# A change to a kernel

A Trainium2 kernel in raw Bass. Each change is traced through the code before it is run; then its result is given, and at the end why.

## The inputs

From the reference program:

~~~python
D_MODEL = 1024
BATCH = 1
SEQ = 512
DEPTH = 1
CHUNK = 64
N_LEFT_CHUNKS = 8
BAND = (N_LEFT_CHUNKS + 1) * CHUNK
D_MIX = D_MODEL
D_ATTN = D_MIX // 2
HEAD_DIM = 64
N_HEADS = D_ATTN // HEAD_DIM
D_POOL = D_MIX - D_ATTN
POOL_WINDOWS = (2, 4, 8, 16)
N_POOL_GROUPS = len(POOL_WINDOWS)
POOL_GROUP_DIM = D_POOL // N_POOL_GROUPS
REL_CLIP = 128
N_REL = 2 * REL_CLIP + 1
D_FF = 2816
D_IN = 3 * D_ATTN + D_POOL
EPS = 1e-6
NEG_INF = -1e30
N_DIFF_HEADS = 4
DIFF_HEAD_DIM = 64
DIFF_V_DIM = 2 * DIFF_HEAD_DIM
DIFF_WIDTH = N_DIFF_HEADS * DIFF_V_DIM
N_MLSTM_HEADS = 4
MLSTM_QK_DIM = 64
MLSTM_V_DIM = 128
MLSTM_WIDTH = N_MLSTM_HEADS * MLSTM_V_DIM
MIX_WIDTH = DIFF_WIDTH + MLSTM_WIDTH
CONV_WIDTH = 4
Q_BLOCK = 128
D_FF_2 = 4 * D_MODEL
ROPE_THETA = 10000.0
IN_WIDTH = sum(IN_SIZES)
IN_OFFSETS = tuple(int(o) for o in np.cumsum(IN_SIZES)[:-1])
CONV_CH = 2 * N_MLSTM_HEADS * MLSTM_QK_DIM
_drawn_inputs = setup_inputs
def setup_inputs(seed=0):
    out = dict(first_inputs(seed))
    for name, value in second_inputs(seed + 1).items():
        if name != "x":
            out[name + "_2"] = value
    return out
def setup_inputs(seed=0):
    import zlib
    import numpy as np
    out = dict(_drawn_inputs(seed))
    spreads = {}
    factors = {'q_norm': 4.405, 'k_norm': 4.821, 'conv_b_2': 8.0, 'b_igate_2': 8.0, 'lambda_k2_2': 6.17}
    for name, (base, spread) in spreads.items():
        noise = np.random.default_rng([zlib.crc32(name.encode()), seed]).standard_normal(out[name].shape)
        drawn = base * np.exp(spread * noise) if base else spread * noise
        out[name] = __import__('jax').numpy.asarray(drawn.astype(out[name].dtype))
    for name, factor in factors.items():
        out[name] = (out[name] * factor).astype(out[name].dtype)
    return out
~~~

## The kernel

This version passes the check below. Parts that the changes do not touch are left out, as marked.

~~~python
from contextlib import ExitStack
import numpy as np
import concourse.bass as bass
from concourse import mybir
ALU = mybir.AluOpType
ACT = mybir.ActivationFunctionType
F32 = mybir.dt.float32
F32R = mybir.dt.float32r
P = 128
S = 512
TT = S // P
D = 1024
# ... lines 13 to 30 left out
C_IDENT, C_FLIP, C_SWAP, C_HSUM, C_ONES, C_MASKT, C_CAUSAL = (128 * i for i in range(7))
C_HROW = 7 * 128
C_COS, C_SIN = C_HROW, C_HROW + 512
C_SEL4 = C_HROW + 1024
C_POOL = C_SEL4 + 512
C_ALL = C_POOL + 64
def shape_constants():
# ... lines 38 to 42 left out
    c[partner, C_SWAP + p] = 1.0
# ... lines 44 to 69 left out
BLK, NBLK = numbered([
# ... lines 71 to 73 left out
    ("gate", 1), ("dqk", 8), ("dv", 4), ("mqk", 4), ("mv", 4), ("mo", 4), ("out2", 8),
    ("f3_up0", HALF), ("f3_dn0", 2 * DT), ("f3_up1", HALF), ("f3_dn1", 2 * DT)])
RES, NRES = numbered([
# ... lines 77 to 79 left out
    ("gate", 1), ("dqk", 8), ("dv", 4), ("mqk", 4), ("mv", 4), ("mo", 4), ("out2", 8),
# ... lines 81 to 94 left out
def build(nc, t):
    with ExitStack() as ctx:
        def sb(name, shape, dt=F32, stack=ctx):
            return stack.enter_context(nc.sbuf_tensor(name, shape, dt))
        def sem(name):
            return ctx.enter_context(nc.semaphore(name))
# ... lines 101 to 104 left out
        over = []
        for r in range(3):
            with ExitStack() as s:
                over.append(sb(f"region{r}_f32", [P, 16, S], F32, s))
# ... lines 109 to 115 left out
        const = sb("const", [P, C_ALL])
# ... lines 117 to 148 left out
        rel_back = sb("rel_back", [HEADS, REL_ROW])
        with ExitStack() as s:
            ff_z = sb("ff_z", [P, 2, S], F32, s)
            ff_t = sb("ff_t", [P, 2, S], F32, s)
            with ExitStack() as s2:
                ff_u = sb("ff_u", [P, 2, S], F32, s2)
                ff_s = sb("ff_s", [P, 2, S], F32, s2)
                y_tmp = sb("y_tmp", [P, 2, S], F32, s2)
            with ExitStack() as s2:
                f3_rest = sb("f3_rest", [P, DT, S], F32R, s2)
        with ExitStack() as s:
            u_pad = sb("u_pad", [P, 4, PAD + S], F32, s)
            win = sb("win", [P, 2, PAD + S], F32, s)
            with ExitStack() as s2:
                head_sq = sb("head_sq", [P, 2, S], F32, s2)
                head_select = sb("head_select", [P, 2 * S], F32R, s2)
                head_rows = sb("head_rows", [P, S], F32R, s2)
            with ExitStack() as s2:
                a_s = sb("a_s", [P, 2, S], F32, s2)
                a_p = sb("a_p", [P, 3, S], F32, s2)
                bias = sb("bias", [P, 4, S], F32, s2)
                a_min = sb("a_min", [P, 4 * HEADS], F32, s2)
                a_sum = sb("a_sum", [P, 4 * HEADS], F32, s2)
                a_rec = sb("a_rec", [P, 4 * HEADS], F32, s2)
                a_full, a_bc = sq, sq_sum
        with ExitStack() as s:
            max_rows = sb("max_rows", [P, S], F32R, s)
            rstd_rows = sb("rstd_rows", [P, S], F32R, s)
            select4 = sb("select4", [P, TT * P], F32R, s)
            gate_col = sb("gate_col", [P, 2, TT, MH], F32, s)
            a_col, comb_col = gate_col[:, 0, :, :], gate_col[:, 1, :, :]
            floor_col = sb("floor_col", [P, TT, MH], F32, s)
            m_ss = sb("m_ss", [P, MH * TT], F32, s)
            m_dn = sb("m_dn", [P, MH * TT], F32, s)
            m_fac = sb("m_fac", [P, MH * TT], F32, s)
            with ExitStack() as s2:
# ... lines 185 to 191 stand in the diff
                d_mask = sq_sum[:, 0, :]
                d_min = sb("d_min", [P, 32], F32, s2)
                d_sum = sb("d_sum", [P, 32], F32, s2)
                d_rec = sb("d_rec", [P, 32], F32, s2)
                d_lam = sb("d_lam", [P, 16], F32, s2)
                c_acc = sb("c_acc", [P, 4, S], F32, s2)
            with ExitStack() as s2:
                m_e = sb("m_e", [P, 3, S], F32, s2)
                m_dm = sb("m_dm", [P, 2, TT, P], F32, s2)
                m_num = sb("m_num", [P, MH, 2, 2 * MV], F32, s2)
                m_tok = sb("m_tok", [P, 2, TT, P], F32, s2)
                m_sqs = sq[:].rearrange("p a (b n) -> p (a b) n", n=P)
                m_full = m_e
                d_full = m_tok[:].rearrange("p a b n -> p a (b n)")
        x_tok = over[2][:, 0:8, :].rearrange("p a b -> p (a b)").rearrange("p (t d) -> p t d", t=TT)
        qk_raw = over[2][:, 8:16, :]
        by_token = lambda a: a.rearrange("p a b -> p (a b)").rearrange("p (t d) -> p t d", t=TT)
        mixed = by_token(over[2][:, 0:8, :])
        x_turn = by_token(over[2][:, 8:16, :])
        x_rows = by_token(x[:, 0:8, :])
        post_row = const[:, C_COS:C_COS + D]
        square_row = sq[:].rearrange("p a b -> p (a b)")
        out_row = sq_sum[:].rearrange("p a b -> p (a b)")
        def x_bank(n):
            return bank[2 + n % 6]
        def f3_half(t, c):
            return over[1][:, (12 if c else 4) + t, :]
        def f3_out(t, c):
            return over[1][:, (8 if c else 0) + t, :]
        def f3_in(k):
            return (part[1][:, k, :], part[1][:, 8 + k, :]) if k < 4 else (f3_rest[:, k - 4, :], f3_rest[:, k, :])
        def out2_bank(c, t):
            return bank[(6, 7, 1, 0)[t] if c else t]
        def f3_bank(c, t):
            return bank[(RES["f3_dn0"] + t) % BANKS if c else 4 + t]
        o_diff = over[1][:, 4:8, :]
# ... lines 228 to 230 left out
        plain = over[2][:, 8:13, :].rearrange("p a b -> p (a b)").rearrange("p (b n) -> p b n", n=P)
# ... lines 232 to 239 left out
        mv_plain = over[2][:].rearrange("p a b -> p (a b)")[:, 0:TT * MH * MV].rearrange("p (k h c) -> p k h c", k=TT, h=MH)
        def weight_of(u):
            return over[2][:, 8 + u % WSLOTS, 0:S - u % TT * P]
        def num_bank(h, j):
            return (6, 7, 1)[(2 * h + j // 2) % 3]
        bank = [ctx.enter_context(nc.psum_tensor(f"bank{i}", [P, S], F32)) for i in range(8)]
# ... lines 246 to 253 left out
        acc_ready, acc_free = sem("acc_ready"), sem("acc_free")
# ... lines 255 to 269 left out
        w_dram = {n: t[n][0] for n in ("ffn1_w_gate", "ffn1_w_up", "ffn1_w_down", "w_in", "w_out",
                                       "ffn2_w_gate", "ffn2_w_up", "ffn2_w_down", "w_in_2", "w_out_2",
                                       "w_up_2", "w_down_2")}
        w_dram = {n: a.rearrange("(k p) n -> p k n", p=P) for n, a in w_dram.items()}
        CI = lambda c, n=P, rows=P: const[0:rows, c:c + n]
# ... lines 275 to 280 left out
        def free_bank(pe, r, it=None, step=0):
# ... lines 282 to 286 left out
        def block_ready(pe, b, it=None, step=0):
# ... lines 288 to 296 left out
        def w_tiles(b, width=P):
            hi, lo = w_high[b % RING], w_low[b % RING]
            return (hi[:].rearrange("p (k n) -> p k n", n=width), lo[:].rearrange("p (k n) -> p k n", n=width))
        def fetch(sp, b, src, it=None, step=0, width=P):
            if it is not None:
                sp.wait_ge(w_used, it * step + (b - RING + 1))
            elif b >= RING:
                sp.wait_ge(w_used, b - RING + 1)
            dst = w_raw[b % RING][:].rearrange("p (k n) -> p k n", n=width)
            nk = src.shape[1]
            sp.dma_start(dst[:, 0:nk, :], src).then_inc(landed[b % RING], 16)
        def sp_up(sp, name, mats, ht0, tiles):
            per = RING // len(mats)
            def turn(it):
                q = 0
                for j in range(per):
                    for m in mats:
# ... lines 314 to 317 left out
                        if it is None:
                            src = w_dram[m][:, :, (ht0 + j) * P:(ht0 + j + 1) * P]
                        else:
                            src = w_dram[m][:, :, bass.ds(it * (per * P) + (ht0 + j) * P, P)]
                        fetch(sp, b, src, it, RING)
                        q += 1
            first = 1 if BLK[name] == 0 else 0
            if first:
                turn(None)
                sp.dma_start(const[:, P:C_ALL], t["const"][:, P:C_ALL]).then_inc(const_in, 16)
            with sp.Fori(first, tiles // per) as it:
                turn(it)
        def sp_down(sp, name, m, k0, nk):
            pieces = [(min(k, k0 + nk - 8), 8) for k in range(k0, k0 + nk, 8)]
            per = RING // len(pieces)
            with sp.Fori(0, DT // per) as it:
                q = 0
                for j in range(per):
                    for k, n in pieces:
                        fetch(sp, BLK[name] + q, w_dram[m][:, k:k + n, bass.ds(it * (per * P) + j * P, P)], it, RING)
                        q += 1
        def sp_cols(sp, name, m, tiles, col0):
            for j in range(tiles):
                fetch(sp, BLK[name] + j, w_dram[m][:, :, col0 + j * P:col0 + (j + 1) * P])
        def sp_rows(sp, name, m, col0):
            for j in range(4):
                fetch(sp, BLK[name] + j, w_dram[m][:, 2 * j:2 * j + 2, col0:col0 + S], width=S)
        def sp_half(sp, name, m, c, k0, blocks):
            for j in range(blocks):
                fetch(sp, BLK[name] + blocks * c + j, w_dram[m][:, k0 + 2 * j:k0 + 2 * j + 2, c * S:(c + 1) * S], width=S)
        out_stored, x_spilled, y_final = sem("out_stored"), sem("x_spilled"), sem("out_part_ready")
        x_returned = [sem(f"x_returned{c}") for c in range(4)]
        x_spill = nc.dram_tensor("x_spill", [P, TT, D], F32).ap()
        rel_pad_dram = nc.dram_tensor("rel_padded_rows", [HEADS, REL_ROW], F32).ap()
        rel_rep_dram = nc.dram_tensor("rel_repeated_rows", [P, HEADS * REL_ROW], F32).ap()
        y_sq, h_stat, h_std, h_rec, h_bc, qk_full_ready = (sem(n) for n in (
            "head_sq_ready", "head_stat_added", "head_std_ready", "head_rstd_ready", "head_bc_ready",
            "qk_full_ready"))
        h_turned, h_rows_hi, h_rows_lo = sem("head_rstd_turned"), sem("head_rows_hi"), sem("head_rows_lo")
        e_rturned, e_rows_hi, e_rows_lo = sem("d_rstd_turned"), sem("d_rows_hi"), sem("d_rows_lo")
        select_made, select4_made = sem("head_select_made"), sem("select4_made")
        a_score, a_biased, a_exp, a_turned, a_thi, a_tlo, a_weighed, a_ohi, a_olo = (sem(n) for n in (
            "scores_ready", "scores_biased", "exp_ready", "probs_turned", "turned_hi",
            "turned_lo", "values_weighed", "head_out_hi", "head_out_lo"))
        a_recip, a_spread, a_spread_out, a_normed = sem("sums_inverted"), sem("inverses_spread"), sem("inverses_copied"), sem("head_out_normed")
        far_copied = sem("far_copied")
        pool_done, pd_hi, pd_lo = sem("pooled"), sem("pooled_hi"), sem("pooled_lo")
        x_scaled = sem("x_scaled")
        g_abs, g_exp, g_ln, g_rows, g_turn, g_cols = (sem(n) for n in (
            "gate_abs", "gate_exp", "gate_ln", "gate_rows_ready", "gate_turned", "gate_cols_ready"))
# ... lines 368 to 374 stand in the diff
                                    "turned_kept", "out_ready", "sq_ready", "out_copied", "stat_added",
                                    "variance_ready", "std_ready", "rstd_ready", "bc_ready", "normed", "normed_hi", "normed_lo"))
        c_sum, c_tanh, c_act, c_hi, c_lo, mo_tanh = (sem(n) for n in (
            "conv_ready", "conv_tanh", "conv_silu", "conv_hi", "conv_lo", "gate_o_tanh"))
        mv_ready = sem("mv_ready")
        m_bc, m_score, m_diag, m_exp, m_prod, m_pv, m_floor, m_nsq, m_ncp, m_var, m_std, m_scaled, m_turned, m_norm, m_hi, m_lo = (
            sem("m_" + n) for n in ("rows_spread", "scores_ready", "diag_ready", "exp_ready", "weights_ready", "values_added", "floor_ready", "num_sq_ready",
                                    "num_copied", "variance_ready", "std_ready", "num_scaled", "num_turned",
                                    "normed", "normed_hi", "normed_lo"))
        block = ctx.enter_context(nc.Block())
        @block.sync
        def _(sp):
            sp.dma_start(const[:, 0:P], t["const"][:, 0:P]).then_inc(ident_in, 16)
            for c in range(4):
                cols = slice(2 * P * c, 2 * P * (c + 1))
                sp.dma_start(x_tok[:, :, cols], t["x"][0].rearrange("(t p) d -> p t d", p=P)[:, :, cols]).then_inc(x_in[c], 16)
                if c == 0:
                    fetch(sp, 0, w_dram["ffn1_w_gate"][:, :, 0:P])
            fetch(sp, 1, w_dram["ffn1_w_up"][:, :, 0:P])
            sp_up(sp, "f1_up0", ("ffn1_w_gate", "ffn1_w_up"), 0, HALF)
            sp_down(sp, "f1_dn0", "ffn1_w_down", 0, HALF)
            sp_up(sp, "f1_up1", ("ffn1_w_gate", "ffn1_w_up"), HALF, FT - HALF)
            sp_down(sp, "f1_dn1", "ffn1_w_down", HALF, FT - HALF)
            sp_cols(sp, "qk", "w_in", 8, 0)
            sp_rows(sp, "v", "w_in", S * 2)
            for j in range(4):
                fetch(sp, BLK["u"] + j, w_dram["w_in"][:, :, 3 * S + (3 - j) * P:3 * S + (4 - j) * P])
            fetch(sp, BLK["poolw"], t["pool_w"][0].rearrange("g c d -> c g d"))
            sp_cols(sp, "out1", "w_out", 8, 0)
            sp.wait_ge(qk_full_ready, 8)
            sp.dma_start(const[:, C_COS:C_COS + 2 * S], t["const"][:, C_ALL:]).then_inc(rope_in_sem, 16)
            sp_up(sp, "f2_up0", ("ffn2_w_gate", "ffn2_w_up"), 0, HALF)
            sp_down(sp, "f2_dn0", "ffn2_w_down", 0, HALF)
            sp_up(sp, "f2_up1", ("ffn2_w_gate", "ffn2_w_up"), HALF, FT - HALF)
            sp_down(sp, "f2_dn1", "ffn2_w_down", HALF, FT - HALF)
            b = BLK["gate"]
            sp.wait_ge(w_used, b - RING + 1)
            gw = w_raw[b % RING][:].rearrange("p (k n) -> p k n", n=P)
# ... lines 413 to 420 stand in the diff
                src = t[name][0].copy()
                return bass.AP(src.tensor, src.offset, [[0, P], [1, D]])
            sp.wait_ge(r_full, 8)
            sp.dma_start(post_row, row("norm_mix_post_2")).then_inc(rows_in, 16)
            sp_cols(sp, "mo", "w_in_2", 4, 2560)
            sp_half(sp, "out2", "w_out_2", 0, 0, 4)
            sp.wait_ge(e_biased, 8 * DH)
            sp.dma_start(out_row, row("norm_mlp_post_2")).then_inc(rows_in, 16)
            sp_half(sp, "out2", "w_out_2", 1, 0, 4)
            sp_up(sp, "f3_up0", ("w_up_2",), 0, HALF)
            for c in range(2):
                sp_half(sp, "f3_dn0", "w_down_2", c, 0, 8)
            sp_up(sp, "f3_up1", ("w_up_2",), HALF, HALF)
            for c in range(2):
                sp_half(sp, "f3_dn1", "w_down_2", c, HALF, 8)
            for i in range(2 * TT):
                t_, c = i // 2, 1 - i % 2
                sp.wait_ge(y_final, i + 1)
                sp.dma_start(t["out"][0][t_ * P:(t_ + 1) * P, c * S:(c + 1) * S],
                             x_rows[:, t_, c * S:(c + 1) * S]).then_inc(out_stored, 16)
            sp.wait_ge(out_stored, 16 * 2 * TT)
        SMALL = []
        @block.scalar
        def _(act):
            def load(dst, src):
                SMALL.append(1)
                with nc.allow_non_contiguous_dma("small vectors, once"):
                    act.dma_start(dst, src).then_inc(small_in, 16)
            def column(v):
                return v.rearrange("(n p) -> p n", p=P)
            act.dma_start(rel_rows[:], t["rel_bias"][0]).then_inc(rel_in, 16)
            with nc.allow_non_contiguous_dma("small vectors, once"):
                act.dma_start(gains[:, 0, :], column(t[GAINS[0]][0])).then_inc(gain_in, 16)
            smalls = [(gains[:, i + 1, :], column(t[n][0])) for i, n in enumerate(GAINS[1:])]
            smalls += [(qk_gain[64 * half:64 * half + 64, i:i + 1], t[n].rearrange("a d -> d a"))
                       for i, n in enumerate(("q_norm", "k_norm")) for half in range(2)]
            smalls += [(pool_gain[:], column(t["pool_scale"][0]))]
# ... lines 458 to 570 left out
            def ffn(f, hid):
# ... lines 572 to 574 left out
                def each(n):
                    if f == 1 and n == 0:
                        act.wait_ge(small_in, 16 * len(SMALL))
                        act.wait_ge(const_in, 16)
                        act.copy(ones_r[:], CI(C_ONES)).then_inc(ev_hi, 1)
# ... lines 580 to 590 left out
            def bias_load(h):
                if h >= 4:
                    act.wait_ge(a_biased, 2 * TT * (h // 2 - 1))
                for row0, width in ((0, 192), (64, 256)):
                    at = REL_ROW * h + P - 1 - row0
                    first = rel_rep_dram[row0:row0 + 1, at:at + 1].copy()
                    skew = bass.AP(first.tensor, first.offset, [[HEADS * REL_ROW - 1, 64], [1, width]])
                    act.dma_start(bias[row0:row0 + 64, h % 4, 256:256 + width], skew).then_inc(bias_in[h % 4], 16)
# ... lines 599 to 604 left out
            for i in range(8):
# ... lines 606 to 608 left out
                if i == 3:
                    act.copy(head_select[:], const[:, C_HROW:C_HROW + 2 * S]).then_inc(select_made, 1)
# ... lines 611 to 700 left out
            split_hi(BLK["dqk"] + AHEAD)
            act.copy(select4[:], const[:, C_SEL4:C_SEL4 + TT * P]).then_inc(select4_made, 1)
# ... lines 703 to 712 left out
            def rope_in(i):
                act.wait_ge(acc_ready, RES["dqk"] + i + 1)
                if i >= 4:
                    act.wait_ge(r_full, i - 3)
                act.activation(rope_y[:, i % 4, :], bank[(RES["dqk"] + i) % BANKS][:], ACT.Copy,
                               scale=-0.125 if i < 4 else 1.0).then_inc(acc_free, 1)
            for i in range(8):
                if i > 0:
                    split_hi(BLK["dqk"] + i + AHEAD)
# ... lines 722 to 724 left out
            for i in range(6, 8):
# ... lines 726 to 728 left out
                split_hi(BLK["dv"] + i - 6 + AHEAD)
            for i in range(2, 4):
                split_hi(BLK["dv"] + i + AHEAD)
            for i in range(TT):
                act.wait_ge(acc_ready, RES["dv"] + i + 1)
                act.activation(over[2][:, i, :], bank[(RES["dv"] + i) % BANKS][:], ACT.Identity,
# ... lines 735 to 913 left out
        def _(dve):
            chained = [0]
            def link(ins):
                chained[0] += 1
                ins.then_inc(v1, 1)
                dve.wait_ge(v1, chained[0])
# ... lines 920 to 995 left out
            def add_half(n, acc):
                dve.scalar_tensor_tensor(x[:, n, :], acc[:], 0.5, x[:, n, :], ALU.mult, ALU.add).then_inc(acc_free, 1)
# ... lines 998 to 1013 left out
            def pad_rows():
# ... lines 1015 to 1022 left out
                for s_ in range(4):
                    link(dve.memset(bias[0:64, s_, 448:512], BIG))
                    ins = dve.memset(bias[:, s_, 0:256], 0.0)
                ins.then_inc(bias_cleared, 1)
            def small_products():
# ... lines 1028 to 1032 left out
                link(dve.tensor_scalar(qk_gain[:, 0:1], qk_gain[:, 0:1], -0.125, None, ALU.mult))
                link(dve.tensor_scalar(diff_gain[:], diff_gain[:], 1.0 - LAM_INIT, None, ALU.mult))
                link(dve.tensor_scalar(mlstm_gain[:], mlstm_gain[:], 0.5, None, ALU.mult))
            def lam_finish():
                dve.wait_ge(ev_hi, 3)
                link(dve.tensor_tensor(neg_lam[:], lam_ex[:, 1:2], lam_ex[:, 0:1], ALU.subtract))
                link(dve.tensor_scalar(neg_lam[:], neg_lam[:], -LAM_INIT, None, ALU.add))
            def ffn(f, hid):
# ... lines 1041 to 1050 left out
                def two(n, acc):
                    dve.scalar_tensor_tensor(y_tmp[:, n % 2, :], acc[:], 0.5, x[:, n, :], ALU.mult, ALU.add).then_inc(acc_free, 1)
# ... lines 1053 to 1068 left out
            dve.tensor_copy(head_rows[:], const[:, C_HROW:C_HROW + S]).then_inc(select_made, 1)
# ... lines 1070 to 1076 left out
            for i in range(8):
# ... lines 1078 to 1080 left out
                dve.scalar_tensor_tensor(over[1][:, i, :], qk_raw[:, i, :], qk_gain[:, i // 4:i // 4 + 1],
                                         bank[6 + i % 2][:], ALU.mult, ALU.mult).then_inc(qk_full_ready, 1)
            for i in range(TT):
                acc = result(RES["v"] + i)
                dve.tensor_scalar(over[2][:, i, :], acc[:], r_col[:, i:i + 1], None, ALU.mult).then_inc(acc_free, 1)
            def a_min_of(u):
# ... lines 1087 to 1093 left out
                dve.tensor_tensor_reduce(out=a_s[:, u % 2, 0:n], in0=bank[4 + u % 2][:, 0:n],
                                         in1=bias[:, h % 4, S - n:S], scale=1.0, scalar=3e38, op0=ALU.add,
# ... lines 1096 to 1162 left out
            for n in range(DT):
                acc = result(RES["out1"] + n)
                dve.tensor_tensor(x[:, n, :], acc[:], x[:, n, :], ALU.add).then_inc(acc_free, 1)
# ... lines 1166 to 1169 left out
            split_lo(BLK["dqk"] + AHEAD)
            for rows in (max_rows, rstd_rows):
                ins = dve.tensor_copy(rows[:], const[:, C_SEL4:C_SEL4 + S])
            ins.then_inc(rows_filled, 1)
            dve.wait_ge(std_ready, SPREAD["m2"] + 1)
            link(dve.reciprocal(r_col[:, 0:TT], std_col[:, 0:TT]))
            link(dve.tensor_tensor(r_col[:, 2 * TT:3 * TT], r_col[:, 0:TT], r_col[:, 0:TT], ALU.mult))
            dve.tensor_tensor(r_col[:, 3 * TT:4 * TT], bank[4][:, TT:2 * TT], r_col[:, 2 * TT:3 * TT], ALU.mult).then_inc(rcol_ready, 1)
            dve.wait_ge(std_ready, SPREAD["m2"] + 2)
            link(dve.reciprocal(r_col[:, 2 * TT:3 * TT], std_col[:, TT:2 * TT]))
            dve.tensor_tensor(r_col[:, TT:2 * TT], r_col[:, 0:TT], r_col[:, 2 * TT:3 * TT], ALU.mult).then_inc(recip_ready, 1)
            dve.wait_ge(rstd_ready, SPREAD["m2"] + 1)
            acc = result(RES["gate"])
            i_raw, f_raw = scan[:, 3, :], scan[:, 1, :]
            dve.tensor_tensor(i_raw, acc[0:MH, :], rstd[0:MH, :], ALU.mult)
            dve.tensor_tensor(f_raw, acc[32:32 + MH, :], rstd[32:32 + MH, :], ALU.mult).then_inc(acc_free, 1)
            dve.wait_ge(acc_free, RES["gate"] + 1)
            link(dve.tensor_scalar(scan[:, 0, :], f_raw, gate_b[0:MH, 1:2], 0.0, ALU.add, ALU.min))
            logf, f_sum, a_row, m_row = scan[:, 0, :], scan[:, 1, :], scan[:, 2, :], scan[:, 0, :]
            def gate_rows(part_):
                if part_ == 0:
                    dve.wait_ge(g_ln, 1)
                    dve.wait_ge(rows_filled, 1)
                    link(dve.tensor_tensor(logf, logf, scan[:, 2, :], ALU.subtract))
                    link(dve.tensor_tensor_scan(f_sum, logf, const[0:MH, C_SEL4:C_SEL4 + S], 0.0, ALU.add, ALU.min))
                if part_ == 1:
                    link(dve.scalar_tensor_tensor(a_row, i_raw, gate_b[0:MH, 0:1], f_sum, ALU.add, ALU.subtract))
                    link(dve.tensor_tensor_scan(m_row, a_row, a_row, 0.0, ALU.max, ALU.max))
                if part_ == 2:
                    link(dve.tensor_scalar(max_rows[0:MH, :], m_row, -1.0, None, ALU.mult))
                    link(dve.scalar_tensor_tensor(max_rows[32:32 + MH, :], m_row, -1.0, max_rows[0:MH, :].bitcast(F32), ALU.mult, ALU.subtract))
                if part_ == 3:
                    dve.tensor_tensor(f_sum, f_sum, m_row, ALU.add).then_inc(g_rows, 1)
            dve.wait_ge(rope_in_sem, 16)
            tables = const[:, C_COS:C_COS + 2 * S].rearrange("p (a n) -> p a n", a=2)
            dve.tensor_tensor(tables, tables, rstd[:].rearrange("p (a n) -> p a n", a=1).broadcast_to([P, 2, S]),
# ... lines 1206 to 1215 stand in the diff
                if i >= 2:
                    rope_sum(i - 2)
                if i >= 2:
                    gate_rows(i - 2)
            for i in range(6, 8):
                rope_sum(i)
                split_lo(BLK["dv"] + i - 6 + AHEAD)
            split_lo(BLK["dv"] + 2 + AHEAD)
            dve.wait_ge(g_turn, 1)
            dve.tensor_copy(gate_col[:].rearrange("p r t h -> p (r t h)"), bank[5][:, 0:2 * TT * MH]).then_inc(g_cols, 1)
            split_lo(BLK["dv"] + 3 + AHEAD)
            link(dve.memset(d_mask[:, 0:S - P], 0.0))
            link(dve.tensor_copy(d_mask[:, S - P:], CI(C_CAUSAL)))
            def d_min_of(u):
                n = (u // 2 % TT + 1) * P
                dve.wait_ge(e_score, u + 1)
                if u >= 2:
                    dve.wait_ge(e_exp, u - 1)
                dve.tensor_tensor_reduce(out=d_s[:, u % 2, 0:n], in0=bank[4 + u % 2][:, 0:n],
                                         in1=d_mask[:, S - n:S], scale=1.0, scalar=3e38, op0=ALU.add,
                                         op1=ALU.min, accum_out=d_min[:, u:u + 1]).then_inc(e_biased, 1)
            def d_combine(w):
                n = (w % TT + 1) * P
                p0, p1 = d_p[:, 2 * w % 6, 0:n], d_p[:, 2 * w % 6 + 1, 0:n]
                dve.wait_ge(e_exp, 2 * w + 2)
                link(dve.reciprocal(d_rec[:, w:w + 1], d_sum[:, 2 * w + 1:2 * w + 2]))
                link(dve.scalar_tensor_tensor(d_lam[:, w % 16:w % 16 + 1], d_sum[:, 2 * w:2 * w + 1], neg_lam[:], d_rec[:, w:w + 1],
                                              ALU.mult, ALU.mult))
                dve.scalar_tensor_tensor(p0, p1, d_lam[:, w % 16:w % 16 + 1], p0, ALU.mult, ALU.add).then_inc(e_prob, 1)
            def convolve(i):
                o, y = c_acc[:, i, :], mqk_raw[:, i, :]
                link(dve.tensor_scalar(o, y, conv_w[:, CONV - 1, i:i + 1], conv_b[:, i:i + 1], ALU.mult, ALU.add))
                for back in range(1, CONV):
                    ins = dve.scalar_tensor_tensor(o[:, back:], y[:, 0:S - back], conv_w[:, CONV - 1 - back, i:i + 1], o[:, back:], ALU.mult, ALU.add)
                    if back < CONV - 1:
                        link(ins)
                ins.then_inc(c_sum, 1)
            def m_diag_of(h):
# ... lines 1254 to 1256 left out
                dve.tensor_tensor(m_dm[:, h % 2, :, :], bank[0][:].rearrange("p (k n) -> p k n", n=P),
                                  const[:, C_MASKT:C_MASKT + P].rearrange("p (a n) -> p a n", a=1).broadcast_to([P, TT, P]),
                                  ALU.add).then_inc(m_diag, 1)
# ... lines 1260 to 1269 left out
            def conv_silu(i):
                dve.wait_ge(c_tanh, i + 1)
                dve.scalar_tensor_tensor(c_acc[:, i, :], mqk_raw[:, i, :], 1.0, c_acc[:, i, :], ALU.add, ALU.mult).then_inc(c_act, 1)
# ... lines 1273 to 1315 left out
            for u in range(MH * TT + 4):
# ... lines 1317 to 1324 left out
                if u == 1:
# ... lines 1326 to 1328 left out
                    link(dve.scalar_tensor_tensor(by_token(head_rstd), first, EPS, first, ALU.mult, ALU.mult))
                    dve.scalar_tensor_tensor(head_std[:, 0:TT * DH], bank[2][:, 0:TT * DH], 1.0 / P, head_rstd[:, 0:TT * DH],
                                             ALU.mult, ALU.add).then_inc(e_var, 1)
# ... lines 1332 to 1350 left out
            link(dve.scalar_tensor_tensor(per_head(m_dn[:]), per_head(den), -1.0, floor, ALU.mult, ALU.max))
            link(dve.tensor_tensor(m_dn[:], m_dn[:], den, ALU.max))
            link(dve.tensor_tensor(m_dn[:], m_dn[:], m_dn[:], ALU.mult))
            dve.wait_ge(m_nsq, MH * TT)
            dve.scalar_tensor_tensor(m_dn[:], m_dn[:], EPS, m_ss[:], ALU.mult, ALU.add).then_inc(m_var, 1)
            dve.wait_ge(m_std, 1)
            link(dve.reciprocal(m_fac[:], m_dn[:]))
# ... lines 1358 to 1363 left out
            def m_gated(h):
# ... lines 1365 to 1368 left out
                dve.scalar_tensor_tensor(m_full[:, h % 2, :], gate_o[:, h, :], 1.0, bank[4 + h % 2][:],
                                         ALU.add, ALU.mult).then_inc(m_norm, 1)
# ... lines 1371 to 1389 left out
            def mix_scale(t_):
                mix_gained(1, t_)
                dve.wait_ge(token_std, TOKEN_STD["mix"] + t_ + 1)
                link(dve.reciprocal(mix_r[:, t_:t_ + 1], mix_std[:, t_:t_ + 1]))
                if t_ >= 2:
                    dve.wait_ge(p_turned, t_ - 1)
                dve.tensor_scalar(mix_ident[:, t_ % 2, :], CI(C_IDENT), mix_r[:, t_:t_ + 1], None, ALU.mult).then_inc(p_ident, 1)
# ... lines 1397 to 1405 left out
            dve.tensor_scalar(mix_ss[:, 0, :], mix_ss[:, 0, :], EPS, None, ALU.add).then_inc(q_ready, 1)
# ... lines 1407 to 1417 left out
            def x_add(t_):
                dve.wait_ge(p_turned, t_ + 1)
                dve.scalar_tensor_tensor(x_rows[:, t_, :], mixed[:, t_, :], mix_r[:, t_:t_ + 1], x_rows[:, t_, :],
                                         ALU.mult, ALU.add).then_inc(x_new, 1)
# ... lines 1422 to 1436 left out
            link(dve.tensor_scalar(pre_ss[:], pre_ss[:], EPS, None, ALU.add))
            link(dve.reciprocal(pre_q[:, 0, :], pre_ss[:]))
            dve.tensor_tensor(pre_q[:, 1, :], pre_q[:, 0, :], pre_q[:, 0, :], ALU.mult).then_inc(q_ready, 1)
            up("f3_up1", part[0], False)
            def out_sum(c, t_):
                acc = f3_acc("f3_dn1", c, t_)
                dve.tensor_tensor(f3_half(t_, c), acc[:], f3_half(t_, c), ALU.add).then_inc(o_sum, 1)
# ... lines 1444 to 1447 left out
            def out_final(c, t_):
                dve.scalar_tensor_tensor(x_rows[:, t_, c * S:(c + 1) * S], f3_out(t_, c), out_r[:, t_:t_ + 1],
                                         x_rows[:, t_, c * S:(c + 1) * S], ALU.mult, ALU.add).then_inc(y_final, 1)
# ... lines 1451 to 1459 left out
            link(dve.tensor_tensor(out_ss[:, 0, :], out_ss[:, 0, :], pre_q[:, 1, :], ALU.mult))
            dve.tensor_scalar(out_ss[:, 0, :], out_ss[:, 0, :], EPS, None, ALU.add).then_inc(q_ready, 1)
            for t_ in range(TT):
# ... lines 1463 to 1465 left out
                link(dve.reciprocal(out_r[:, t_:t_ + 1], out_std[:, t_:t_ + 1]))
# ... lines 1467 to 1470 left out
        def _(pool):
            stepped = [0]
            def link(ins):
                stepped[0] += 1
                ins.then_inc(pool_step, 1)
                pool.wait_ge(pool_step, stepped[0])
            def add_square(i, which, first):
# ... lines 1478 to 1480 left out
                else:
                    pool.wait_ge(sq_added, i)
                    pool.tensor_tensor(sq_sum[:, which, :], sq_sum[:, which, :], sq[:, i % 2, :], ALU.add).then_inc(sq_added, 1)
# ... lines 1484 to 1489 left out
            for j in range(4):
# ... lines 1491 to 1494 left out
                for k in range(g + 1):
                    dst = win[:, k % 2, :]
                    link(pool.tensor_tensor(dst[:, PAD:], src[:, PAD:], src[:, PAD - 2 ** k:PAD - 2 ** k + S], ALU.add))
                    src = dst
                link(pool.tensor_tensor(src[:, PAD:2 * PAD], src[:, PAD:2 * PAD], const[:, C_POOL + 16 * g:C_POOL + 16 * (g + 1)], ALU.mult))
                link(pool.tensor_scalar(src[:, PAD:], src[:, PAD:], 0.5 ** (g + 1), None, ALU.mult))
# ... lines 1501 to 1508 left out
            for i in range(8):
                pool.wait_ge(acc_free, RES["dqk"] + i + 1)
                if i >= 2:
                    pool.wait_ge(r_full, i - 1)
                pool.tensor_tensor(rope_c[:, i % 2, :], rope_y[:, i % 4, :], const[:, C_COS:C_COS + S], ALU.mult).then_inc(r_cos, 1)
        @block.tensor
        def _(pe):
# ... lines 1516 to 1519 left out
            def norm_stat(name, sums=1):
                pe.wait_ge(sq_added, SQ[name] + DT * sums)
                for s_ in range(sums):
                    for i in range(TT):
                        mm = pe.matmul(bank[4][:, s_ * TT + i:s_ * TT + i + 1], sq_sum[:, s_, i * P:(i + 1) * P],
                                       const[:, C_ONES:C_ONES + 1], start=True, stop=True)
                mm.then_inc(stat_ready, 1)
            def norm_spread(name):
# ... lines 1528 to 1534 left out
                for i in range(TT):
                    mm = pe.matmul(bank[5][:, i * P:(i + 1) * P], r_col[:, col + i:col + i + 1].broadcast_to([P, P]), CI(C_IDENT),
# ... lines 1537 to 1627 left out
            for n in range(DT):
# ... lines 1629 to 1632 left out
                for i in range(TT):
                    mm = pe.transpose(x_bank(n)[:, i * P:(i + 1) * P], x_tok[:, i, n * P:(n + 1) * P], CI(C_IDENT))
                mm.then_inc(x_turned, 1)
            def lam_sum():
                pe.wait_ge(lam_made, 1)
                pe.matmul(bank[5][:, 0:2], const[0:64, C_ONES:C_ONES + P], lam_pr[0:64, :], start=True, stop=True).then_inc(lam_summed, 1)
# ... lines 1639 to 1647 left out
            def head_stat(i):
                pe.wait_ge(y_sq, i + 1)
                for t_ in range(TT):
                    c = 2 * HEADS * t_ + 2 * i
                    mm = pe.matmul(bank[4][:, c:c + 2], head_sq[:, i % 2, t_ * P:(t_ + 1) * P], const[:, C_HSUM:C_HSUM + 2],
                                   start=True, stop=True)
                mm.then_inc(h_stat, 1)
            def turn_rstd(dst, n, ready, done):
                pe.wait_ge(ready, 1)
                for t_ in range(TT):
                    mm = pe.transpose(dst[0:n, t_ * P:(t_ + 1) * P], head_rstd[:, n * t_:n * (t_ + 1)], CI(C_IDENT))
# ... lines 1659 to 1695 left out
            def a_scores(w):
                p, q = divmod(w, TT)
                n = (q + 1) * P
                for c in range(2):
# ... lines 1700 to 1704 left out
                    pe.matmul(bank[4 + c][:, 0:n], over[1][rows_, p, q * P:(q + 1) * P], over[1][rows_, 4 + p, 0:n],
                              start=True, stop=True).then_inc(a_score, 1)
            def a_weigh(p, k):
# ... lines 1708 to 1712 left out
                for c in range(2):
                    pe.matmul(bank[p % 2][64 * c:64 * (c + 1), k * P:], over[2][:, k, P * p + 64 * c:P * p + 64 * (c + 1)],
                              plain_keys(c, k), start=k == 0, stop=k == TT - 1).then_inc(a_weighed, 1)
            def a_weigh_cols(p, q0, q1):
# ... lines 1717 to 1720 left out
                for k in range(q1):
                    for c in range(2):
                        mm = pe.matmul(bank[p % 2][64 * c:64 * (c + 1), max(k, q0) * P:q1 * P],
                                       over[2][:, k, P * p + 64 * c:P * p + 64 * (c + 1)], plain_keys(c, k, max(k, q0), q1),
# ... lines 1725 to 1739 left out
            def a_turn(w):
                q = w % TT
                for c in range(2):
# ... lines 1743 to 1746 left out
                    for k in range(q + 1):
                        place = k if c == 0 else q - k
                        mm = pe.transpose(bank[6 + c][:, place * P:(place + 1) * P], a_p[:, u % 3, k * P:(k + 1) * P], CI(C_IDENT))
                    mm.then_inc(a_turned, 1)
            def a_spread_sums(p):
# ... lines 1752 to 1754 left out
                for q in range(TT):
                    for c in range(2):
                        at = 8 * p + TT * c + q
                        mm = pe.matmul(bank[2][64 * c:64 * (c + 1), q * P:(q + 1) * P], a_rec[:, at:at + 1].broadcast_to([P, 64]),
                                       CI(C_IDENT), start=True, stop=True)
                mm.then_inc(a_spread, 1)
            def d_turn(w):
# ... lines 1762 to 1765 left out
                for k in range(q + 1):
                    place = k if h % 2 == 0 else q - k
                    mm = pe.transpose(bank[6 + w % 2][:, place * P:(place + 1) * P], d_p[:, 2 * w % 6, k * P:(k + 1) * P], CI(C_IDENT))
                mm.then_inc(e_turned, 1)
            def d_weigh(h, k):
# ... lines 1771 to 1774 left out
                mm = pe.matmul(bank[h % 2][:, k * P:], over[2][:, k, P * h:P * (h + 1)], plain_keys(h % 2, k), start=k == 0, stop=k == TT - 1)
                if k == TT - 1:
                    mm.then_inc(e_out, 1)
            pe.wait_ge(h_rows_lo, 1)
            side_steps("u", 0, DT, x_in1, 5)
            pe.wait_ge(acc_free, RES["v"] + TT)
            pe.wait_ge(qk_full_ready, 8)
            fill = (2, 2, 2, 2, 2, 2, 2, 1, 1, 2, 2, 1, 1, 2, 0, 0)
            for w in range(2 * HEADS):
                p, q = divmod(w, TT)
                a_scores(w)
                if w >= 5:
                    a_weigh((w - 5) // TT, (w - 5) % TT)
                if w >= 1:
                    a_turn(w - 1)
                side_steps("u", DT + sum(fill[:w]), DT + sum(fill[:w + 1]), x_in1)
                if w >= 5 and q == 1:
                    a_spread_sums(p - 1)
            a_weigh(2, TT - 1)
            pool_product(0)
            a_weigh_cols(3, 0, TT - 1)
            a_turn(2 * HEADS - 1)
            a_spread_sums(3)
            pool_product(1)
            pool_product(2)
            a_weigh_cols(3, TT - 1, TT)
            pool_product(3)
            def mixed_in(k):
                if k == 7:
                    pe.wait_ge(a_normed, 3)
                if k >= 4:
                    pe.wait_ge(acc_free, RES["poolw"] + 8 - k)
                else:
                    pe.wait_ge(a_olo, 4)
            columns("out1", 8, lambda k: parts(1, k if k < 4 else 11 - k), need=mixed_in, order=(7, 6, 5, 4, 0, 1, 2, 3))
            ffn(2, 0, 1)
            x_in2 = lambda k: parts(0, k)
            block_ready(pe, BLK["gate"])
# ... lines 1813 to 1823 stand in the diff
                    pe.wait_ge(x_new, X_NEW["f2"] + DT)
                    pe.wait_ge(rstd_ready, SPREAD["m2"] + 1)
                if g >= 2:
                    pe.wait_ge(x_kept, g - 1)
                for j in range(4):
# ... lines 1829 to 1842 stand in the diff
                    pe.wait_ge(g_rows, 1)
                    pe.wait_ge(x_kept, 2 * TT)
                    for row, place in ((2, 0), (1, TT)):
                        for i in range(TT):
                            mm = pe.transpose(bank[5][:, (place + i) * MH:(place + i + 1) * MH], scan[:, row, i * P:(i + 1) * P],
                                              const[0:MH, C_IDENT:C_IDENT + MH])
                    mm.then_inc(g_turn, 1)
            values("dv", 0, after_dv)
            def d_scores(u):
                w, c = divmod(u, 2)
                h, q = divmod(w, TT)
                n, rows_ = (q + 1) * P, slice(64 * c, 64 * c + 64)
                if u >= 2:
                    pe.wait_ge(e_biased, u - 1)
                pe.matmul(bank[4 + u % 2][:, 0:n], over[1][rows_, h, q * P:(q + 1) * P], over[1][rows_, 4 + h, 0:n],
                          start=True, stop=True).then_inc(e_score, 1)
            def head_sums(dst, h, squares):
                for t_ in range(TT):
                    mm = pe.matmul(dst[:, MH * t_ + h:MH * t_ + h + 1], squares[:, t_ * P:(t_ + 1) * P], const[:, C_ONES:C_ONES + 1],
                                   start=True, stop=True)
                return mm
            def spread4(dst, h, rows):
                return pe.matmul(dst[:], select4[:, P * h:P * (h + 1)], rows[:], start=True, stop=True)
            def d_stat(h):
                pe.wait_ge(e_sq, h + 1)
                head_sums(bank[2], h, sq[:, h % 2, :]).then_inc(e_stat, 1)
            def m_spread_max(h):
                if h == 0:
                    pe.wait_ge(e_copied, 3)
                else:
                    pe.wait_ge(m_exp, TT * h)
                spread4(bank[0], h, max_rows).then_inc(m_bc, 1)
            def m_scores(u):
                h, k = divmod(u, TT)
                rows_ = slice(64 * (h % 2), 64 * (h % 2) + 64)
                qt, kt = h // 2, 2 + h // 2
# ... lines 1879 to 1922 left out
            pe.wait_ge(r_full, 8)
            pe.wait_ge(g_cols, 1)
            for w in range(4 * DH + 8):
                if w < 4 * DH:
                    d_scores(2 * w)
                    d_scores(2 * w + 1)
                    if w == 0:
                        pe.wait_ge(acc_free, RES["dv"] + TT)
# ... lines 1931 to 1968 left out
            def m_turn(h):
# ... lines 1970 to 1974 left out
                for t_ in range(TT):
                    mm = pe.transpose(bank[4 + h % 2][:, t_ * P:(t_ + 1) * P], m_tok[:, h % 2, t_, :], CI(C_IDENT))
# ... lines 1977 to 1991 left out
            def turn_mixed(t_):
# ... lines 1993 to 1998 left out
                for n in range(DT):
                    pe.matmul(where(n), x_rows[:, t_, n * P:(n + 1) * P], CI(C_IDENT), start=n % 4 == 0, stop=False)
# ... lines 2001 to 2092 left out
_INS = ["x", "ffn1_norm", "ffn1_w_gate", "ffn1_w_up", "ffn1_w_down", "mix_norm", "w_in", "q_norm", "k_norm", "rel_bias",
        "pool_w", "pool_scale", "w_out", "ffn2_norm", "ffn2_w_gate", "ffn2_w_up", "ffn2_w_down", "final_norm",
        "norm_mix_pre_2", "w_in_2", "conv_w_2", "conv_b_2", "b_igate_2", "b_fgate_2", "lambda_q1_2", "lambda_k1_2",
        "lambda_q2_2", "lambda_k2_2", "diff_norm_2", "mlstm_norm_2", "w_out_2", "norm_mix_post_2", "norm_mlp_pre_2",
        "w_up_2", "w_down_2", "norm_mlp_post_2"]
def kernel(**inputs):
# ... lines 2099 to 2102 left out
    for name in _INS + ["const"]:
        a = shape_constants() if name == "const" else np.ascontiguousarray(inputs[name])
# ... lines 2105 to 2110 left out
~~~

## The check

Each version is built for the chip and then run in the instruction-level simulator with its race detector on. The run must end, and the outputs must be finite and agree with the reference within bounds. A version can fail by a data race, a semaphore race, a deadlock, NaN or inf, wrong values, a read of memory that it has not written, or a refusal by the build. The simulator fills memory that was never written with NaN and refuses most reads of bytes that still belong to an earlier tile.

## Change 1, to the kernel above

~~~diff
--- before.py
+++ after.py
@@ -185,7 +185,7 @@
                 scan = sb("scan", [MH, 4, S], F32, s2)
                 rope_y = sb("rope_y", [P, 4, S], F32, s2)
                 rope_c = sb("rope_c", [P, 2, S], F32, s2)
-                rope_s = sb("rope_s", [P, 2, S], F32, s2)
+                rope_w = sb("rope_w", [P, 2, S], F32, s2)
             with ExitStack() as s2:
                 d_s = sb("d_s", [P, 2, S], F32, s2)
                 d_p = sb("d_p", [P, 6, S], F32, s2)
@@ -368,7 +368,7 @@
         rope_in_sem = sem("rope_tables_in")
         rows_filled = sem("rows_filled")
         tables_scaled = sem("rope_tables_scaled")
-        r_perm, r_cos = sem("rope_swapped"), sem("rope_cos_ready")
+        r_perm, r_cos = [sem("rope_swapped0"), sem("rope_swapped1")], sem("rope_cos_ready")
         r_full = sem("rope_ready")
         e_score, e_biased, e_exp, e_prob, e_turned, e_kept, e_out, e_sq, e_copied, e_stat, e_var, e_std, e_rec, e_bc, e_full, e_hi, e_lo = (
             sem("d_" + n) for n in ("scores_ready", "scores_masked", "exp_ready", "probs_ready", "probs_turned",
@@ -413,8 +413,20 @@
             with nc.allow_non_contiguous_dma("eight columns of w_in_2"):
                 sp.dma_start(gw[:, :, 0:MH], w_dram["w_in_2"][:, :, 3072:3076]).then_inc(landed[b % RING], 16)
                 sp.dma_start(gw[:, :, 32:32 + MH], w_dram["w_in_2"][:, :, 3076:3080]).then_inc(gate_in, 16)
-            sp_cols(sp, "dqk", "w_in_2", 8, 0)
-            sp_rows(sp, "dv", "w_in_2", 1024)
+            def swap_halves(i):
+                sp.wait_ge(acc_free, RES["dqk"] + i + 1)
+                if i >= 2:
+                    sp.wait_ge(r_full, i - 1)
+                for p0 in range(0, P, 32):
+                    p1 = p0 ^ 32
+                    sp.dma_start(rope_w[p0:p0 + 32, i % 2, :], rope_y[p1:p1 + 32, i % 4, :]).then_inc(r_perm[i % 2], 16)
+            for j in range(8):
+                fetch(sp, BLK["dqk"] + j, w_dram["w_in_2"][:, :, j * P:(j + 1) * P])
+                if j >= 4:
+                    swap_halves(j - 4)
+            for j in range(4):
+                fetch(sp, BLK["dv"] + j, w_dram["w_in_2"][:, 2 * j:2 * j + 2, 1024:1024 + S], width=S)
+                swap_halves(4 + j)
             sp_cols(sp, "mqk", "w_in_2", 4, 1536)
             sp_rows(sp, "mv", "w_in_2", 2048)
             def row(name):
@@ -1206,10 +1218,10 @@
                               ALU.mult).then_inc(tables_scaled, 1)
             dve.wait_ge(tables_scaled, 1)
             def rope_sum(i):
-                dve.wait_ge(r_perm, i + 1)
-                link(dve.tensor_tensor(rope_s[:, i % 2, :], bank[6 + i % 2][:], const[:, C_SIN:C_SIN + S], ALU.mult))
+                dve.wait_ge(r_perm[i % 2], 64 * (i // 2 + 1))
+                link(dve.tensor_tensor(rope_w[:, i % 2, :], rope_w[:, i % 2, :], const[:, C_SIN:C_SIN + S], ALU.mult))
                 dve.wait_ge(r_cos, i + 1)
-                dve.tensor_tensor(over[1][:, i, :], rope_c[:, i % 2, :], rope_s[:, i % 2, :], ALU.add).then_inc(r_full, 1)
+                dve.tensor_tensor(over[1][:, i, :], rope_c[:, i % 2, :], rope_w[:, i % 2, :], ALU.add).then_inc(r_full, 1)
             for i in range(8):
                 if i > 0:
                     split_lo(BLK["dqk"] + i + AHEAD)
@@ -1813,11 +1825,6 @@
             free_bank(pe, RES["gate"])
             finish(tile(BLK["gate"], RES["gate"], x_in2, need=lambda k: pe.wait_ge(xt_lo, GEN["m2"] + k + 1), m=36))
             norm_stat("m2", 2)
-            def swap_halves(i):
-                pe.wait_ge(acc_free, RES["dqk"] + i + 1)
-                if i >= 2:
-                    pe.wait_ge(r_full, i - 1)
-                pe.matmul(bank[6 + i % 2][:], CI(C_SWAP), rope_y[:, i % 4, :], start=True, stop=True).then_inc(r_perm, 1)
             def turn_x(g):
                 t_, half = divmod(g, 2)
                 if g == 0:
@@ -1829,14 +1836,10 @@
                     mm = pe.transpose(bank[4 + half][:, j * P:(j + 1) * P], x[:, 4 * half + j, t_ * P:(t_ + 1) * P], CI(C_IDENT))
                 mm.then_inc(x_turned, 1)
             def after_dqk(i):
-                if i >= 3:
-                    swap_halves(i - 3)
                 if i >= 2:
                     turn_x(i - 2)
             columns("dqk", 8, x_in2, after_dqk, need=lambda k: norm_spread("m2") if k == 6 else None)
             def after_dv(j):
-                for i in ((5, ), (6,), (7,), (), (), (), (), ())[j]:
-                    swap_halves(i)
                 if j < 2:
                     turn_x(6 + j)
                 if j == 2:
~~~

### Trace

**Step 1. The hunks.**
- Allocation: `rope_s` becomes `rope_w`, same shape `[P, 2, S]` F32, same place in the stack.
- Semaphores: `r_perm` becomes a list of two; `r_cos` stays single.
- SP: `sp_cols("dqk")` and `sp_rows("dv")` become explicit fetch loops, with `swap_halves(i)` between fetches. Each issues four 32-partition DMAs from `rope_y[:, i % 4]` to `rope_w[:, i % 2]`.
- DVE: `rope_sum` waits `r_perm[i % 2]` for `64 * (i // 2 + 1)`, multiplies `rope_w` by sine in place and adds.
- PE: `swap_halves` with its matmuls into banks 6 and 7 goes, as do its calls in `after_dqk` and `after_dv`.

**Step 2. Names and space.** `rope_w` has the bytes of `rope_s`, so the layout is unchanged. In the printed lines every use of `rope_s` and of the scalar `r_perm` is rewritten. The `sp` loops name `BLK`, `w_dram` and `fetch`, all defined above. Left-out lines could hold another use, but none is printed.

**Step 3. Are the replaced fetches the same blocks?** `sp_cols(..., 8, 0)` fetched columns `j * P:(j + 1) * P`, and so does the new loop. `sp_rows("dv", 1024)` fetched rows `2j:2j+2`, columns 1024 to 1536, `width=S`; the new call is identical. Block numbers and `landed` slots keep their order.

**Step 4. Does the DMA make the same permutation?** The old matmul gave `out[p] = y[partner]`, from `c[partner, C_SWAP + p] = 1.0`, without a sign. The new one gives p0 = 0, 32, 64, 96 from p1 = 32, 0, 96, 64: halves exchanged inside each 64-row head. The definition of `partner` is left out; the name `swap_halves` and 64-wide heads fit p ^ 32. Any sign must therefore be in the sine table, which is unchanged. Source and destination are F32 in SBUF, each partition run is 2 KiB, and partitions come from dim 0. SP may issue such a plain copy.

**Step 5. Semaphore counts.** Swaps 0, 2, 4, 6 raise `r_perm[0]` to 64, 128, 192, 256; the waits for i = 0, 2, 4, 6 ask for the same values. Odd swaps match on the other semaphore. The Trainium skill's DMA page warns that two DMAs in flight sharing a semaphore make intermediate counts meaningless. Here four share one, but the wait asks for the full 64. Could swap 2 add before the wait for 64 is met? It waits `r_full >= 1`, raised by `rope_sum(0)` after that wait. So no foreign increment can help.

**Step 6. Is `rope_y` ready, and kept long enough?** `rope_in(i)` writes it and carries `.then_inc(acc_free, 1)`; SP waits `acc_free >= RES["dqk"] + i + 1`, the count Pool also waits for on the same data. Reuse: `rope_in(4)` writes slot 0 after `r_full >= 1`. `rope_sum(0)` gives that only after `r_perm[0] >= 64`, hence after the DMA reads ended, and after `r_cos >= 1`. For i = 7, `r_full >= 4` covers slot 3 likewise.

**Step 7. `rope_w` slots.** Swap 2 overwrites slot 0 after `r_full >= 1`, whose increment sits on the add that reads slot 0. Swap 7 waits `r_full >= 6`, so `rope_sum(5)` is done. The in-place multiply goes through `link`, which waits before the add. Its operands coincide exactly, and `tensor_tensor` has no two-port mode, so no half is overwritten ahead of its read. All three operands start at partition 0.

**Step 8. Earlier tenants of these bytes.** These bytes were shared with attention scratch (`bias`). The old first writer was DVE; now it is a DMA. Is it ordered after the last reader? It follows `rope_in(0)`, which follows dqk column 0, computed from parts of x after the second FFN, with weights that both ACT and DVE have split for the block. The attention output was consumed to produce that x. The accesses to the overlaid buffers are partly unprinted, yet nothing shown touches the bytes at this time. Later `c_acc` and `m_tok` come after `rope_sum(7)` in DVE order and after `r_full >= 8` on PE.

**Step 9. Can SP block itself?** This is the sharpest question, since SP now holds back weight fetches. Swap k follows the fetch of block dqk k + 4, with dv counted as 8 to 11. Swap 0 needs `rope_in(0)`, which needs PE column 0 and the ACT splits before it. The values of `RING`, `AHEAD` and the ACT lines 722 to 728 are left out. The sizes (`HALF` = 16 from the f3 loops, 6 remaining tiles) allow RING = 4.

If `rope_in(i)` stands in ACT trip i, it follows `split_hi(dqk + i + AHEAD)`; block i + 4 is already fetched, enough for AHEAD up to 4. If it stands at trip i + 2, it follows the split of i + 2 + AHEAD, which is enough for AHEAD up to 2 only; AHEAD = 3 would wait for dqk5 behind swap 0. The printed lines do not decide between these.

**Step 10. DVE side of the cycle.** `rope_sum(k)` follows `split_lo(dqk + k + 2 + AHEAD)`. With AHEAD = 2 that is block k + 4, already fetched before swap k. With AHEAD = 3 it is k + 5, which sits behind swap k + 1; that swap needs only `r_full >= k`, that is `rope_sum(k - 1)`, so it still moves. A middle trip, swap 4: after dv0, it needs `rope_in(4)`, which waits `r_full >= 1`, and `r_full >= 3`. `rope_sum(2)` is in DVE trip 4. No return edge.

**Step 11. The tail.** `rope_sum(6)` needs swap 6, after the fetch of dv2; that fetch needs about dqk6 used by PE. `rope_sum(7)` needs swap 7, after dv3, with `r_full >= 6`. Splits dv + AHEAD and dv + 1 + AHEAD follow those sums. With AHEAD = 2 they are dv2 and dv3, both fetched already. The mqk fetches come after swap 7, which no longer waits for any mqk block.

**Step 12. What the removed PE waits ordered.** `swap_halves` on PE waited `acc_free` and `r_full`, and protected banks 6 and 7. Those banks are no longer written here. Column results have their own `free_bank`. `turn_x` keeps its `x_kept` waits, `after_dv(2)` keeps `g_rows` and `x_kept`, and the scores still wait `r_full >= 8` and `g_cols`. SP's `post_row` load over the cosine table still waits `r_full >= 8`.

**Step 13. Weighing.** The riskiest new access is the DMA write of `rope_w`, closed by `sp.wait_ge(r_full, i - 1)` and the full 64 count. The remaining doubt is the unseen AHEAD and ACT placement in step 9; the printed lines give no actual cycle. The forecast is a pass, with a deadlock as the next likeliest outcome.

Verdict before the run: it passes the check (chance of passing: 77 in 100).

### Result

The version passed the check. It also gave the right result on a Trainium2 chip.

## Why change 1 passed

A near version failed with a semaphore race:

~~~text
SemaphoreRace: DVE (I-3552) waits for semaphore $208 rope_swapped >= 64, which can be met by SP (I-430) (incremented it to 16), SP (I-431) (incremented it to 32), SP (I-432) (incremented it to 48), SP (I-433) (incremented it to 64) and also by SP (I-433) (incremented it to 64), SP (I-437) (incremented it to 80), SP (I-438) (incremented it to 96), SP (I-439) (incremented it to 112): on hardware the wait may pass after either.
~~~

From that version to this one:

~~~diff
--- before.py
+++ after.py
@@ -369,5 +369,5 @@
         rows_filled = sem("rows_filled")
         tables_scaled = sem("rope_tables_scaled")
-        r_perm, r_cos = sem("rope_swapped"), sem("rope_cos_ready")
+        r_perm, r_cos = [sem("rope_swapped0"), sem("rope_swapped1")], sem("rope_cos_ready")
         r_full = sem("rope_ready")
         e_score, e_biased, e_exp, e_prob, e_turned, e_kept, e_out, e_sq, e_copied, e_stat, e_var, e_std, e_rec, e_bc, e_full, e_hi, e_lo = (
@@ -420,5 +420,5 @@
                 for p0 in range(0, P, 32):
                     p1 = p0 ^ 32
-                    sp.dma_start(rope_w[p0:p0 + 32, i % 2, :], rope_y[p1:p1 + 32, i % 4, :]).then_inc(r_perm, 16)
+                    sp.dma_start(rope_w[p0:p0 + 32, i % 2, :], rope_y[p1:p1 + 32, i % 4, :]).then_inc(r_perm[i % 2], 16)
             for j in range(8):
                 fetch(sp, BLK["dqk"] + j, w_dram["w_in_2"][:, :, j * P:(j + 1) * P])
@@ -1219,5 +1219,5 @@
             dve.wait_ge(tables_scaled, 1)
             def rope_sum(i):
-                dve.wait_ge(r_perm, 64 * (i + 1))
+                dve.wait_ge(r_perm[i % 2], 64 * (i // 2 + 1))
                 link(dve.tensor_tensor(rope_w[:, i % 2, :], rope_w[:, i % 2, :], const[:, C_SIN:C_SIN + S], ALU.mult))
                 dve.wait_ge(r_cos, i + 1)
~~~

The easiest place to break was the completion count of the swap DMAs. Each `swap_halves(i)` issues four DMAs of 16, so 64 means one whole swap.

In the near version all eight swaps raised one `r_perm`, and `rope_sum(0)` waited for 64. Swap 1 waits only for `acc_free`; its `r_full` wait starts at `i >= 2`. So swap 1's DMAs can be in flight together with swap 0's. The message names that pair: SP I-430 to I-433 raise the count to 64, and I-437 to I-439 raise it further. The wait "may pass after either", so 64 could be reached while part of swap 0 had not landed.

The rule is in the message and in the Trainium skill's DMA page: two DMAs in flight sharing a semaphore can fill each other's count.

The passing version uses `r_perm[i % 2]` and waits for `64 * (i // 2 + 1)`. On one semaphore the next swap is i + 2, and SP holds it with `sp.wait_ge(r_full, i - 1)`. For swap 2 that needs `r_full >= 1`, raised by `rope_sum(0)` after its wait for 64. Within a swap four DMAs still share a semaphore, but only their full sum is awaited.

The trace in hindsight. The forecast was right; step 5 decided it, and it closes exactly the risk the near version shows: "no foreign increment can help" holds because of `r_full`. Step 9 rested on left-out lines: "The printed lines do not decide between these"; steps 10 and 11 assumed values of `AHEAD`, and RING = 4 was inferred. Step 4 took the partner map from a name, step 8 rested on accesses partly unprinted. The result settles these doubts: no deadlock, the right permutation, no stale bytes. Step 7's slot waits recount correctly: swap 7 needs `r_full >= 6`. One sentence of step 10 is false: with AHEAD = 3, block k + 5 is fetched right after swap k and before swap k + 1, so it sits behind swap k, as step 9 itself says of dqk5 and swap 0. Its conclusion stands, because swap k needs only `r_full >= k - 1`, which does not wait for `rope_sum(k)`.

To carry over. When DMAs from successive loop trips may be in flight together, check that a wait's count on their semaphore can be met only by the DMAs it means; a semaphore per slot suffices where the slot's next DMAs are issued only after that wait has passed.
